# A change to a kernel

A Trainium2 kernel in raw Bass. Each change is traced through the code before it is run; then its result is given, and at the end why.

## The inputs

From the reference program:

~~~python
D_MODEL = 2048
BATCH = 1
SEQ = 512
DEPTH = 1
CTX_LEN = 256
GRID_W = 64
N_DIR = 2
D_MIX = D_MODEL
SSD_WIDTH = D_MIX // 2
GDN_WIDTH = D_MIX - SSD_WIDTH
SSD_HEAD_DIM = 64
SSD_HEADS = SSD_WIDTH // SSD_HEAD_DIM
SSD_GROUPS = 2
SSD_HEADS_PER_GROUP = SSD_HEADS // SSD_GROUPS
SSD_STATE = 128
SSD_CONV_DIM = SSD_WIDTH + 2 * SSD_GROUPS * SSD_STATE
GDN_HEAD_DIM = 128
GDN_HEADS = GDN_WIDTH // GDN_HEAD_DIM
GDN_CONV_DIM = 3 * GDN_WIDTH
CONV_K = 5
CHUNK = 128
EPS = 1e-6
OFF_XBC = D_MIX
OFF_DT = OFF_XBC + SSD_CONV_DIM
OFF_QKV = OFF_DT + N_DIR * SSD_HEADS
OFF_BETA = OFF_QKV + GDN_CONV_DIM
OFF_ALPHA = OFF_BETA + N_DIR * GDN_HEADS
IN_DIM = OFF_ALPHA + N_DIR * GDN_HEADS
DEPTH_2 = 2
N_MEM = 256
W_MEM = D_MODEL // 4
W_CONV = (D_MODEL - W_MEM) // 2
W_DIFF = D_MODEL - W_MEM - W_CONV
W_MIX = W_CONV + W_DIFF + W_MEM
CONV_GROUP_DIM = 128
CONV_GROUPS = W_CONV // CONV_GROUP_DIM
CONV_WIDTH = 3
DIFF_V_DIM = 128
DIFF_HALF_DIM = 64
MEM_HEAD_DIM = 128
def setup_inputs(seed=0):
    out = dict(first_inputs(seed))
    for name, value in second_inputs(seed + 1).items():
        if name != "x":
            out[name + "_2"] = value
    return out
def setup_inputs(seed=0):
    import zlib
    import numpy as np
    out = dict(_drawn_inputs(seed))
    spreads = {}
    factors = {'c_ctx': 3.634,
     'b_ada': 3.205,
     'conv_ssd_b': 5.177,
     'ssd_d': 3.224,
     'ssd_norm_w': 2.763,
     'gdn_norm_w': 4.775,
     'conv_b_2': 6.095,
     'diff_q_norm_g_2': 7.679,
     'diff_k_norm_g_2': 8.0,
     'lambda_k2_2': 5.373,
     'diff_head_norm_g_2': 7.5,
     'mem_norm_g_2': 8.0,
     'mem_q_norm_g_2': 8.0,
     'mem_k_norm_g_2': 8.0}
    for name, (base, spread) in spreads.items():
        noise = np.random.default_rng([zlib.crc32(name.encode()), seed]).standard_normal(out[name].shape)
        drawn = base * np.exp(spread * noise) if base else spread * noise
        out[name] = jnp.asarray(drawn.astype(out[name].dtype))
    for name, factor in factors.items():
        out[name] = (out[name] * factor).astype(out[name].dtype)
    return out
~~~

## The kernel

This version passes the check below. Parts that the changes do not touch are left out, as marked.

~~~python
import numpy as np
import concourse.bass as bass
from concourse import mybir
from contextlib import ExitStack
F32 = mybir.dt.float32
F32R = mybir.dt.float32r
BF16 = mybir.dt.bfloat16
ACT = mybir.ActivationFunctionType
ALU = mybir.AluOpType
AX = mybir.AxisListType
P = 128
D = 2048
KT = D // P
LAT, CTX = 512, 256
TOK = LAT + CTX
# ... lines 16 to 18 left out
SSD_W, SSD_H, SSD_P, SSD_N, SSD_G = 1024, 16, 64, 128, 2
GDN_W, GDN_H = 1024, 8
# ... lines 21 to 26 left out
LCH, CCH = LAT // P, CTX // P
NCH = LCH + CCH
SCAN = ([LCH + c for c in range(CCH)] + list(range(LCH)),
        [LCH + c for c in range(CCH)][::-1] + list(range(LCH))[::-1])
BETA0, ALPHA0 = 2 * SSD_H, 2 * SSD_H + 2 * GDN_H
# ... lines 32 to 40 left out
NLEVEL = 7
# ... lines 42 to 97 left out
    def sb(self, name, shape, dt=F32):
        return self.ctx.enter_context(self.nc.sbuf_tensor(f"{self.name}_{name}", shape, dt))
# ... lines 100 to 104 left out
def bc(ap, n, at):
    v = ap.unsqueeze(at)
    shape = list(v.shape)
    shape[at] = n
    return v.to_broadcast(shape)
# ... lines 110 to 114 left out
    for rows in ROWS:
# ... lines 116 to 129 left out
def front(nc, dr, cols, c_lat, ident, x_sb, rs, unit_stage, unit_loaded, obuf, kv_stored):
    UK, UN, DEEP, SLOTS = 2, KT // 2, 6, 4
    NB, NK, LEAD, AHEAD = 2 * D // 512, LAYERS * 2 * W_MEM // 512, 4, 6
# ... lines 133 to 157 left out
        rows = ph.sb("rows", [4, 2, 512])
# ... lines 159 to 163 left out
        turned, mst = ph.pb("turned"), ph.pb("mst")
# ... lines 165 to 305 left out
                def take(b):
                    dve.wait_ge(unit_done, last_of["a", b] + 1)
                    if b >= 2:
                        dve.wait_ge(mod_turned, b - 1)
                    dve.tensor_copy(rows[:, b % 2, :], acc[b % 2][0:4, :]).then_inc(row_ready, 1)
# ... lines 311 to 380 left out
Q_NA, Q_EA, Q_ETOT, Q_DT, Q_DTEND = range(5)
Q_BETA, Q_NEA, Q_BEND = Q_DT, Q_DT, Q_DTEND
NQ = 5
W_UK = 4
W_U = KT // W_UK
W_DEEP, W_LEAD = 5, 3
# ... lines 387 to 394 left out
    for t, (kind, n) in enumerate(W_TILES):
# ... lines 396 to 407 left out
def project_and_scan(nc, dr, cols, c_lat, x, stage, w_loaded, wg, kv_stored, tq, ident):
    UK, DEEP, SLOTS, OB = W_UK, W_DEEP, 4, 3
    GW, HG = SSD_W // SSD_G, SSD_H // SSD_G
    W = NCH * NSMALL
    tile_no = {tile: t for t, tile in enumerate(W_TILES)}
    LEAD = W_LEAD
# ... lines 414 to 482 left out
        lg, a, tot = (area[:, 8 * TOK + n * W:8 * TOK + (n + 1) * W] for n in range(3))
        cum = area[:, 8 * TOK + 3 * W:8 * TOK + 3 * W + 3 * P].rearrange("p (n q) -> p n q", n=3)
        E = area[:, 0:2048].rearrange("p (j d c q) -> p j d c q", j=2, d=2, c=LCH)
# ... lines 486 to 508 left out
        turned, taken, cb_done, cb_taken = ph.sem("turned"), ph.sem("taken"), ph.sem("cb_done"), ph.sem("cb_taken")
# ... lines 510 to 958 left out
                def take(e):
                    kind, n, part = e
                    dve.wait_ge(turned, turn_no[e] + 1)
                    if kind == "y":
                        dve.wait_ge(evacuated, tile_no["z", n] + 1)
                        dve.tensor_tensor(zt[:, n % 4, :], tb[:], zt[:, n % 4, :], ALU.mult).then_inc(taken, 1)
                        return
                    c0, nch = (0, LCH) if part == 0 else (LCH, CCH)
                    dst = b_tok[:, c0:c0 + nch, :] if kind == "b" else x_tok[:, c0:c0 + nch, n % 4 * P:(n % 4 + 1) * P]
                    dve.tensor_copy(dst, tb[:, 0:nch * P].rearrange("p (c e) -> p c e", c=nch)).then_inc(taken, 1)
# ... lines 969 to 1062 left out
def gdn(nc, dr, cols, tq, ident):
    HG = 4
    NG = GDN_H // HG
    GW = HG * P
    LV = NLEVEL - 1
# ... lines 1068 to 1083 stand in the diff
        if i + 1 < NG:
# ... lines 1085 to 1094 stand in the diff
        return divmod(s, NCH)
    def lat_before(s):
        i, t = split_step(s)
        return i * LCH + max(0, t - CCH)
# ... lines 1099 to 1103 left out
    with Phase(nc, "gdn") as ph:
        qT, kT, vT = ph.sb("qT", [P, HG, LAT]), ph.sb("kT", [P, HG, TOK]), ph.sb("vT", [P, HG, TOK])
        zT = ph.sb("zT", [P, HG, LAT])
        sk, sq = ph.sb("sk", [P, HG, LAT]), ph.sb("sq", [P, HG, LAT])
        k_tok, v_tok = ph.sb("k_tok", [P, NCH, GW]), ph.sb("v_tok", [P, NCH, GW])
        kk, kq = ph.sb("kk", [P, NCH, GW]), ph.sb("kq", [P, LCH, GW])
        E = ph.sb("E", [P, 2, HG, NCH, P])
# ... lines 1111 to 1120 stand in the diff
        PT, V, X, Y = ([ph.pb(f"{n}{d}") for d in range(2)] for n in ("PT", "V", "X", "Y"))
        def two(name):
            return [ph.sem(f"{name}{d}") for d in range(2)]
        c_loaded, eps_ready, tt_zeroed = ph.sem("c_loaded"), ph.sem("eps_ready"), ph.sem("tt_zeroed")
# ... lines 1125 to 1128 left out
        kc_root, kl_root, q_root = (ph.sem(n) for n in ("kc_root", "kl_root", "q_root"))
        kc_unit, kl_unit, q_unit = (ph.sem(n) for n in ("kc_unit", "kl_unit", "q_unit"))
        item_done, item_a, item_d = ph.sem("item_done"), ph.sem("item_a"), ph.sem("item_d")
        es_ready, at_ready, a1_ready, tb0_ready, attn_ready = (two(n) for n in ("es_ready", "at_ready", "a1_ready", "tb0_ready", "attn_ready"))
        pm_done, q_ready, t0_ready, upd_done, ev_done = (two(n) for n in ("pm_done", "q_ready", "t0_ready", "upd_done", "ev_done"))
        tb_ready = two("tb_ready")
        ks_done, qs_done, r_ready, y_done, vp_ready, vn_ready = (
            two(n) for n in ("ks_done", "qs_done", "r_ready", "y_done", "vp_ready", "vn_ready"))
        ds_done, av_done, s_ready, oq_done, o_done = (two(n) for n in ("ds_done", "av_done", "s_ready", "oq_done", "o_done"))
        o_zeroed, osq_ready, var_ready, std_ready, o_normed = (ph.sem(n) for n in ("o_zeroed", "osq_ready", "var_ready", "std_ready", "o_normed"))
        stored = ph.sem("stored")
        def per_head(ap):
            return ap.rearrange("p (h e) -> p h e", h=HG)
        def narrow(h):
            return slice(h * HALF, (h + 1) * HALF)
        def narrow_t(h):
            return slice(BW + h * HALF, BW + (h + 1) * HALF)
        def late(d):
            return slice((1 - d) * HALF, (2 - d) * HALF)
        def across(rows):
            return HALVES[1 - HALVES.index(rows)]
        def q_rows(rows, v):
            return across(rows) if v >= 2 else rows
        def new_tt_rows(rows, v):
            return rows if v == LV - 1 else across(rows)
        def early(d):
            return slice(d * HALF, (d + 1) * HALF)
        def block_at(h, part):
            return slice(h * P + part.start, h * P + part.stop)
        def col(q, i, c, d, h, first, n=1):
            at = i * HG + first + d * GDN_H + h
            return tq[:, q, c, at:at + n]
        def wait_taken(eng, e):
            eng.wait_ge(item_d if e[1] in ON_DVE else item_a, taken_no[e])
# ... lines 1163 to 1169 left out
        with nc.Block() as block:
            @block.sync
            def _(sp):
                def rows(src, i, at):
                    return src[at + i * GW:at + (i + 1) * GW, :].rearrange("(k p) t -> p k t", p=P)
                def load_ctx(i):
                    if i:
                        for d in range(2):
                            sp.wait_ge(ks_done[d], 1 + (i - 1) * (NCH - 1))
                        sp.wait_ge(item_done, item_no[i - 1, "kk", 5] + 1)
                        sp.wait_ge(item_done, item_no[i - 1, "k", 5] + 1)
                    sp.dma_start(kT[:, :, LAT:TOK], rows(dr.kvT, i, 0)[:, :, LAT:TOK]).then_inc(kc_loaded, 16)
                    for d in range(2):
                        if i:
                            sp.wait_ge(es_ready[d], (i - 1) * NCH + 2)
                        at = ALPHA0 + d * GDN_H + i * HG
# ... lines 1186 to 1192 stand in the diff
                        if i:
                            sp.wait_ge(attn_ready[d], LCH * i)
                            sp.wait_ge(es_ready[d], NCH * i)
                        at = ALPHA0 + d * GDN_H + i * HG
                        sp.dma_start(lat_part(d), dr.arow[at:at + HG, 0:LAT].partition_broadcast(P)).then_inc(el_loaded, 16)
                    if i:
                        for d in range(2):
                            sp.wait_ge(ks_done[d], (NCH - 1) * i)
                        sp.wait_ge(item_done, item_no[i - 1, "kq", 2] + 1)
                    sp.dma_start(kT[:, :, 0:LAT], rows(dr.kvT, i, 0)[:, :, 0:LAT]).then_inc(kl_loaded, 16)
# ... lines 1203 to 1230 left out
            def _(pool):
                for d in range(2):
                    op = pool.memset(TT[:, d], 0.0)
                op.then_inc(tt_zeroed, 1)
                pool.wait_ge(c_loaded, 64)
                def decayed(s):
                    i, t = split_step(s)
                    for d in range(2):
                        c = chunk(s, d)
                        if c >= LCH:
# ... lines 1241 to 1260 stand in the diff
                decayed(0)
                begin(0)
                for s in range(STEPS):
# ... lines 1264 to 1282 stand in the diff
                    i, kind, c = e
                    n = item_no[e]
                    bank = Y[n % 2]
                    if n >= 2:
                        wait_taken(pe, order[n - 2])
# ... lines 1288 to 1307 left out
                    if kind in ("v", "k", "kk", "kq"):
                        for h in range(HG):
                            out, at = bank[:, h * P:(h + 1) * P], slice(c * P, (c + 1) * P)
                            if kind in ("v", "k"):
# ... lines 1312 to 1356 stand in the diff
                        mm = pe.matmul(bank[:, h * P:(h + 1) * P], lhs(h), rhs[:, h * P:(h + 1) * P], start=True, stop=True)
                    mm.then_inc(sem, 1)
                def scan(d, s, part):
# ... lines 1360 to 1362 left out
                    if part == 1 and t:
                        pe.wait_ge(s_ready[d], states_before(s))
                        pe.wait_ge(o_done[d], lat_before(s))
                        heads_product(X[d], lambda h: kT[:, h, at], S[:, d, :], ks_done[d])
                    if part == 2 and lat:
                        pe.wait_ge(r_ready[d], s + 1)
# ... lines 1369 to 1375 stand in the diff
                            pe.wait_ge(o_done[d], lat_before(s))
                        heads_product(X[d], lambda h: TT[:, d, s % 2, h * P:(h + 1) * P], r[:, d, :], y_done[d])
                    if part == 4 and t < NCH - 1:
                        pe.wait_ge(vp_ready[d], states_before(s) + 1)
                        if lat:
                            pe.wait_ge(vn_ready[d], lat_before(s) + 1)
                        wait_taken(pe, (i, "k", c))
                        heads_product(X[d], lambda h: k_tok[:, c, h * P:(h + 1) * P], vp[:, d, :], ds_done[d])
                    if part == 5 and lat:
                        pe.wait_ge(vn_ready[d], lat_before(s) + 1)
# ... lines 1386 to 1417 stand in the diff
            def _(act):
                act.wait_ge(eps_ready, 1)
                def take(e):
# ... lines 1421 to 1423 left out
                    bank = Y[item_no[e] % 2]
                    act.wait_ge(item_done, item_no[e] + 1)
                    if kind in ("v", "k"):
# ... lines 1427 to 1430 left out
                        op = act.activation(item_target(e), bank[:], ACT.Copy)
                    if kind == "cs":
                        op = act.activation(sk[:, 2 * c:2 * c + 2, 0:CTX], bank[:].rearrange("p (h t) -> p h t", h=2), ACT.Ln, bias=eps[:, 1:2])
                    if kind == "ks":
# ... lines 1435 to 1457 stand in the diff
                        act.wait_ge(kl_unit, 2 * i)
                    act.activation(sk[:, :, 0:CTX], kT[:, :, LAT:TOK], ACT.Square).then_inc(kc_squared, 1)
                def root_ctx(i):
                    act.drain()
                    act.activation(sk[:, :, 0:CTX], sk[:, :, 0:CTX], ACT.Exp, scale=-0.5).then_inc(kc_root, 1)
                def decay_ctx(i, d):
                    act.wait_ge(ec_shifted[d], i + 1)
                    act.activation(ctx_part(d), ctx_part(d), ACT.Exp).then_inc(ec_ready[d], 1)
                def decay_lat(i, d, half):
                    act.wait_ge(el_shifted[d], i + 1)
                    part = lat_part(d)[:, PAIRS[half], :]
                    act.activation(part, part, ACT.Exp).then_inc(el_ready[d], 1)
                def square_k(i, half):
                    act.wait_ge(kl_loaded, 16 * (i + 1))
                    act.wait_ge(kc_unit, i + 1)
                    act.activation(sk[:, PAIRS[half], :], kT[:, PAIRS[half], 0:LAT], ACT.Square).then_inc(kl_squared, 1)
                def square_q(i, half):
                    act.wait_ge(q_loaded, 16 * (i + 1))
                    if i:
                        act.wait_ge(q_unit, 2 * i)
                    act.activation(sq[:, PAIRS[half], :], qT[:, PAIRS[half], :], ACT.Square).then_inc(q_squared, 1)
                def root(t, half, sem):
                    act.drain()
                    act.activation(t[:, PAIRS[half], :], t[:, PAIRS[half], :], ACT.Exp, scale=-0.5).then_inc(sem, 1)
                def square_o(i, n, half):
                    for d in range(2):
                        act.wait_ge(o_done[d], LCH * i + (3 if n < 2 else LCH))
                    if i:
                        act.wait_ge(o_normed, LCH * i)
                    for h in range(HG)[PAIRS[half]]:
                        op = act.activation(osq[:], o[:, ENDS[n], h * P:(h + 1) * P], ACT.Square, accum_out=var[:, n * HG + h:n * HG + h + 1])
                        act.drain()
                    op.then_inc(osq_ready, 1)
                def root_o(i, first, last):
                    act.wait_ge(var_ready, i * LCH + last)
# ... lines 1493 to 1547 stand in the diff
                    take(e)
                root_ctx(0)
                for d in range(2):
                    decay_ctx(0, d)
                for e in first_items[2:]:
# ... lines 1553 to 1571 stand in the diff
                            square_o(NG - 1, n, half)
                    root_o(NG - 1, 2 * pair, 2 * pair + 2)
            @block.vector
            def _(dve):
# ... lines 1576 to 1579 left out
                def take(e):
                    i, kind, c = e
                    if kind not in ON_DVE:
# ... lines 1583 to 1588 stand in the diff
                        dve.scalar_tensor_tensor(out=zT[:, c, :], in0=bank[:], scalar=cols[:, COL["gdn_norm_w"]:COL["gdn_norm_w"] + 1],
                                                 in1=zT[:, c, :], op0=ALU.mult, op1=ALU.mult).then_inc(item_d, 1)
                        return
                    if kind == "kq" and i:
                        for d in range(2):
                            dve.wait_ge(attn_ready[d], LCH * i)
                    dve.tensor_copy(item_target(e), bank[:]).then_inc(item_d, 1)
# ... lines 1596 to 1600 left out
                def shift_ctx(i, n):
                    d, h = divmod(n, HG)
                    if n == 0:
                        dve.wait_ge(ec_loaded, 32 * (i + 1))
                    op = shift(i, d, h, range(LCH, NCH))
                    if h == HG - 1:
                        op.then_inc(ec_shifted[d], 1)
                def shift_lat(i, n):
                    d, h = divmod(n, HG)
                    if n == 0:
                        dve.wait_ge(el_loaded, 32 * (i + 1))
                    op = shift(i, d, h, range(LCH))
                    if h == HG - 1:
                        op.then_inc(el_shifted[d], 1)
# ... lines 1615 to 1621 left out
                def unit_q(i, half):
                    dve.wait_ge(q_root, 2 * i + half + 1)
                    part = PAIRS[half]
                    dve.tensor_tensor(qT[:, part, :], qT[:, part, :], sq[:, part, :], ALU.mult).then_inc(q_unit, 1)
                def weighted(s, d, heads):
                    i, t = split_step(s)
                    c = chunk(s, d)
                    if heads[0] == 0:
                        wait_taken(dve, (i, "kk", c))
                        dve.drain()
# ... lines 1632 to 1662 stand in the diff
                    lat = c < LCH
                    tiles = [(h, slice(h * P, (h + 1) * P)) for h in range(HG)]
# ... lines 1665 to 1713 left out
                def normalise(n):
                    c = ENDS[n]
                    dve.tensor_tensor(per_head(o[:, c, :]), per_head(o[:, c, :]), bc(var[:, n * HG:(n + 1) * HG], P, 2), ALU.mult).then_inc(o_normed, 1)
                for n in range(2 * HG):
                    shift_ctx(0, n)
                unit_ctx(0)
                for e in first_items:
# ... lines 1721 to 1769 stand in the diff
                    normalise(first)
                    normalise(first + 1)
                for e in last_items:
# ... lines 1773 to 1783 left out
LEAD_TILES, LEAD_K = 4, 4
# ... lines 1785 to 1793 left out
UK = KT // 2
# ... lines 1795 to 1804 left out
        for j, (t, half) in enumerate(UNITS):
# ... lines 1806 to 1821 left out
def layers(nc, dr, cols, c_lat, ident, rs, x, x_rs):
    NQ_ALL = LAYERS * NU
    NG = D // 512
# ... lines 1825 to 1829 left out
    DEEP, SLOTS, LEAD = 4, 4, 3
# ... lines 1831 to 1840 left out
        for t, (kind, _) in enumerate(TILES):
# ... lines 1842 to 1848 left out
        at = [(7, "mk", 0), (11, "mk", 1)]
# ... lines 1850 to 1855 left out
        for beat, kind, n in sorted(at):
# ... lines 1857 to 1866 left out
        at = [(7, "mv", 0), (8, "mv", 1)]
# ... lines 1868 to 1871 left out
        for beat, kind, n in sorted(at):
# ... lines 1873 to 1887 left out
        qs, ks, vT = four[:, 0, :], four[:, 1, :], four[:, 2, :]
# ... lines 1889 to 1896 left out
        PT = room[:, 5120:6144].rearrange("p (j k q) -> p j k q", j=2, k=LCH)
        sq = room[:, 6144:7168].rearrange("p (j t) -> p j t", j=2)
# ... lines 1899 to 1908 left out
        ones, half = ph.sb("ones", [P, P]), ph.sb("half", [P, P])
# ... lines 1910 to 1925 left out
        rs_ready, mk_ready, q_ready, k_ready, mq_ready = (ph.sem(n) for n in ("rs_ready", "mk_ready", "q_ready", "k_ready", "mq_ready"))
        scored, score_read, max_ready, exp_done, p_ready = (ph.sem(n) for n in ("scored", "score_read", "max_ready", "exp_done", "p_ready"))
        turned, taken, pv_done, y_taken, y_done = (ph.sem(n) for n in ("turned", "taken", "pv_done", "y_taken", "y_done"))
# ... lines 1929 to 2712 left out
def program(nc, dr):
    with Phase(nc, "all") as whole:
        cols = whole.sb("cols", [P, NCOL])
        ident = whole.sb("ident", [P, P])
# ... lines 2717 to 2728 left out
        with Phase(nc, "stream") as ph:
            x, x_rs = ph.sb("x", [P, KT, LAT]), ph.sb("x_rs", [P, LAT])
            layers(nc, dr, cols, c_lat, ident, rs, x, x_rs)
def kernel(**inputs):
# ... lines 2733 to 2739 stand in the diff
        a = np.ascontiguousarray(a)
        arrays[f"in_{name}_dram"] = a
# ... lines 2742 to 2752 left out
~~~

## The check

Each version is built for the chip and then run in the instruction-level simulator with its race detector on. The run must end, and the outputs must be finite and agree with the reference within bounds. A version can fail by a data race, a semaphore race, a deadlock, NaN or inf, wrong values, a read of memory that it has not written, or a refusal by the build. The simulator fills memory that was never written with NaN and refuses most reads of bytes that still belong to an earlier tile.

## Change 1, to the kernel above

~~~diff
--- before.py
+++ after.py
@@ -1068,16 +1068,23 @@
     BW = HG * HALF
     HALVES = (slice(0, HALF), slice(HALF, P))
     STEPS = NG * NCH
-    ITEMS = {(0, 0): [("v", 4), ("v", 5)], (0, 1): [("k", 4), ("k", 5)], (0, 2): [("v", 0), ("v", 1)], (0, 3): [("v", 2), ("v", 3)],
-             (0, 4): [("ks", h) for h in range(4)], (0, 5): [("qs", h) for h in range(4)],
-             (1, 1): [("kk", 0), ("kk", 3)], (1, 2): [("kk", 1), ("kk", 2)],
-             (1, 3): [("k", 0), ("k", 1)], (1, 4): [("k", 2), ("k", 3)],
-             (1, 5): [("kq", 0), ("kq", 3)], (1, 6): [("kq", 1), ("kq", 2)]}
-    EARLY = {(4, 0): [("cs", 0), ("cs", 1)], (4, 4): [("kk", 4)], (4, 5): [("kk", 5)]}
-    FINISH = {(2, 1): [("o", 0), ("o", 1)], (2, 2): [("o", 2), ("o", 3)]}
+    SLOTS = range(1, LV)
+    NS = LV - 1
+    ITEMS = {(0, 1): [("v", 4), ("v", 5)], (0, 2): [("k", 4), ("k", 5)], (0, 3): [("v", 0)],
+             (0, 4): [("ks", 0), ("ks", 1)], (0, 5): [("ks", 2), ("ks", 3)],
+             (1, 1): [("qs", h) for h in range(4)], (1, 2): [("kk", 0), ("kk", 3)], (1, 3): [("kk", 1), ("kk", 2)],
+             (1, 4): [("k", 0), ("k", 3)], (1, 5): [("kq", 0), ("kq", 3)],
+             (2, 1): [("kq", 1), ("kq", 2)], (2, 4): [("v", 3)], (2, 5): [("v", 1), ("v", 2)],
+             (3, 1): [("k", 1)], (3, 2): [("k", 2)]}
+    EARLY = {(4, 1): [("cs", 0), ("cs", 1)], (4, 4): [("kk", 4)], (4, 5): [("kk", 5)]}
+    FINISH = {(2, 2): [("o", 0), ("o", 1)], (2, 3): [("o", 2), ("o", 3)]}
+    SHIFTS = ({(0, 1): (0, 1), (0, 2): (2, 3), (0, 3): (4, 5), (0, 4): (6, 7)},
+              {(0, 1): (2,), (0, 2): (3,), (0, 3): (4, 5), (0, 4): (6,), (0, 5): (7,)})
+    SHIFTS_NEXT = {(5, 4): (0,), (5, 5): (1,)}
+    CTX_SHIFTS = {(2, 4): (0,), (2, 5): (1,), (3, 1): (2,), (3, 2): (3,), (3, 3): (4,), (3, 4): (5,), (3, 5): (6, 7)}
     ENDS = (1, 2, 0, 3)
     PAIRS = (slice(0, 2), slice(2, 4))
-    ON_DVE = ("kk", "kq", "o")
+    ON_DVE = ("kk", "kq", "o", "lg")
     def items_at(s, v):
         i, t = divmod(s, NCH)
         out = [(i,) + e for e in ITEMS.get((t, v), ())]
@@ -1085,10 +1092,15 @@
             out += [(i + 1,) + e for e in EARLY.get((t, v), ())]
         if i:
             out += [(i - 1,) + e for e in FINISH.get((t, v), ())]
+        if s and v == 1:
+            out += [(s - 1, "lg", 0)]
         return out
+    def last_update(s, v):
+        return [(s - 1, "lu", 0)] if s and v == 2 else []
     first_items = [(0,) + e for v in sorted(EARLY) for e in EARLY[v]]
+    last_levels = [(STEPS - 1, "lg", 0), (STEPS - 1, "lu", 0)]
     last_items = [(NG - 1,) + e for v in sorted(FINISH) for e in FINISH[v]]
-    order = first_items + [e for s in range(STEPS) for v in range(NLEVEL) for e in items_at(s, v)] + last_items
+    order = first_items + [e for s in range(STEPS) for v in SLOTS for e in last_update(s, v) + items_at(s, v)] + last_levels + last_items
     item_no = {e: n for n, e in enumerate(order)}
     taken_no = {e: sum((f[1] in ON_DVE) == (e[1] in ON_DVE) for f in order[:n + 1]) for n, e in enumerate(order)}
     def split_step(s):
@@ -1111,10 +1123,12 @@
         neg, strict = ph.sb("neg", [P, 2, P]), ph.sb("strict", [P, 2, P])
         level = ph.sb("level", [P, 2, LV, HALF])
         ones = ph.sb("ones", [P, P])
-        AT = ph.sb("AT", [P, 2, 2, GW])
+        AT = ph.sb("AT", [P, 2, 3, GW])
         TU, Q = ph.sb("TU", [P, 2, 2, 2 * BW]), ph.sb("Q", [P, 2, BW])
+        QL = ph.sb("QL", [P, BW])
         TT = ph.sb("TT", [P, 2, 2, GW])
-        attn, r, vn, vp, S = (ph.sb(n, [P, 2, GW]) for n in ("attn", "r", "vn", "vp", "S"))
+        attn = ph.sb("attn", [P, 2, 2, GW])
+        r, vn, vp, S = (ph.sb(n, [P, 2, GW]) for n in ("r", "vn", "vp", "S"))
         o = ph.sb("o", [P, LCH, GW])
         var, osq = ph.sb("var", [P, LCH * HG]), ph.sb("osq", [P, P])
         eps = ph.sb("eps", [P, 2])
@@ -1186,7 +1200,7 @@
                         sp.dma_start(ctx_part(d), dr.arow[at:at + HG, LAT:TOK].partition_broadcast(P)).then_inc(ec_loaded, 16)
                 def load_v(i):
                     if i:
-                        sp.wait_ge(item_done, item_no[i - 1, "v", 3] + 1)
+                        sp.wait_ge(item_done, item_no[i - 1, "v", 2] + 1)
                     sp.dma_start(vT[:], rows(dr.kvT, i, GDN_W)).then_inc(v_loaded, 16)
                 def load_lat(i):
                     for d in range(2):
@@ -1241,20 +1255,20 @@
                             pool.wait_ge(ec_ready[d], i + 1)
                         else:
                             pool.wait_ge(el_ready[d], 2 * i + 2)
-                        if s >= 2:
-                            pool.wait_ge(pm_done[d], (s - 1) * NLEVEL)
-                        pool.tensor_tensor(per_head(AT[:, d, s % 2, :]), E[:, d, :, c, :], bc(strict[:, d, :], HG, 1), ALU.mult)\
+                        if s >= 3:
+                            pool.wait_ge(item_done, item_no[s - 3, "lg", 0] + 1)
+                        pool.tensor_tensor(per_head(AT[:, d, s % 3, :]), E[:, d, :, c, :], bc(strict[:, d, :], HG, 1), ALU.mult)\
                             .then_inc(es_ready[d], 1)
                 def begin(s):
                     for d in range(2):
-                        at = per_head(AT[:, d, s % 2, :])
+                        at = per_head(AT[:, d, s % 3, :])
                         pool.wait_ge(at_ready[d], s + 1)
                         pool.tensor_tensor(at, at, bc(ident[:], HG, 1), ALU.add).then_inc(a1_ready[d], 1)
                         pool.drain()
                         if s >= 2:
-                            pool.wait_ge(y_done[d], s - 1)
+                            pool.wait_ge(item_done, item_no[s - 2, "lg", 0] + 1)
                         for rows in HALVES:
-                            op = pool.tensor_tensor(per_head(TU[rows, d, s % 2, BW:2 * BW]), per_head(AT[rows, d, s % 2, :])[:, :, rows],
+                            op = pool.tensor_tensor(per_head(TU[rows, d, s % 2, BW:2 * BW]), per_head(AT[rows, d, s % 3, :])[:, :, rows],
                                                     bc(level[rows, 1 - d, 0, :], HG, 1), ALU.mult)
                         op.then_inc(tb0_ready[d], 1)
                         pool.drain()
@@ -1264,19 +1278,20 @@
                     i, t = split_step(s)
                     if s + 1 < STEPS:
                         decayed(s + 1)
-                    if t == CCH:
-                        if i:
-                            pool.wait_ge(item_done, item_no[i - 1, "o", HG - 1] + 1)
-                        pool.memset(o[:], 0.0).then_inc(o_zeroed, 1)
                     for d in range(2):
                         c = chunk(s, d)
                         if c < LCH:
                             if t == CCH and d == 0:
                                 wait_taken(pool, (i, "kq", 2))
-                            pool.wait_ge(av_done[d], lat_before(s))
-                            pool.tensor_tensor(per_head(attn[:, d, :]), E[:, d, :, c, :], per_head(kq[:, c, :]), ALU.mult).then_inc(attn_ready[d], 1)
+                            if lat_before(s):
+                                pool.wait_ge(av_done[d], lat_before(s) - 1)
+                            pool.tensor_tensor(per_head(attn[:, d, s % 2, :]), E[:, d, :, c, :], per_head(kq[:, c, :]), ALU.mult).then_inc(attn_ready[d], 1)
                     if s + 1 < STEPS:
                         begin(s + 1)
+                    if t == CCH:
+                        if i:
+                            pool.wait_ge(item_done, item_no[i - 1, "o", HG - 1] + 1)
+                        pool.memset(o[:], 0.0).then_inc(o_zeroed, 1)
             @block.tensor
             def _(pe):
                 def item(e):
@@ -1312,45 +1327,48 @@
                                 mm = pe.transpose(out, (vT if kind == "v" else kT)[:, h, at], ident[:])
                             else:
                                 mm = pe.matmul(out, kT[:, h, at], (kT if kind == "kk" else qT)[:, h, at], start=True, stop=True)
+                    if kind == "lg":
+                        for d in range(2):
+                            pe.wait_ge(ev_done[d], (i + 1) * NS)
+                        for h in range(HG):
+                            for d in range(2):
+                                mm = pe.matmul(bank[late(d), narrow(h)], AT[early(d), d, i % 3, block_at(h, late(d))],
+                                               TU[early(d), d, i % 2, narrow(h)], start=True, stop=True)
+                    if kind == "lu":
+                        wait_taken(pe, (i, "lg", 0))
+                        for d in range(2):
+                            pe.wait_ge(tb_ready[d], (i + 1) * NS)
+                        for h in range(HG):
+                            for d in range(2):
+                                mm = pe.matmul(bank[early(d), narrow(h)], QL[late(d), narrow(h)], TT[late(d), d, i % 2, block_at(h, late(d))],
+                                               start=True, stop=True)
                     if kind == "o":
                         for n in range(LCH):
                             mm = pe.transpose(bank[:, n * P:(n + 1) * P], o[:, n, c * P:(c + 1) * P], ident[:])
                     mm.then_inc(item_done, 1)
                 def grow(d, s, v):
-                    if v == 0:
-                        pe.wait_ge(a1_ready[d], s + 1)
-                        pe.wait_ge(q_ready[d], s * LV)
-                    elif v == 1:
+                    if v == 1:
                         pe.wait_ge(t0_ready[d], s + 1)
-                    else:
-                        pe.wait_ge(ev_done[d], s * LV + v - 1)
+                        pe.wait_ge(q_ready[d], s * NS)
+                    pe.wait_ge(ev_done[d], s * NS + v - 1)
                     for h in range(HG):
-                        if v == LV:
-                            mm = pe.matmul(PT[d][late(d), narrow(h)], AT[early(d), d, s % 2, block_at(h, late(d))], TU[early(d), d, s % 2, narrow(h)],
+                        for rows in HALVES:
+                            mm = pe.matmul(PT[d][q_rows(rows, v), narrow(h)], AT[rows, d, s % 3, block_at(h, rows)], TU[rows, d, s % 2, narrow(h)],
                                            start=True, stop=True)
-                            continue
-                        for rows in HALVES:
-                            right = ident[rows, rows] if v == 0 else TU[rows, d, s % 2, narrow(h)]
-                            mm = pe.matmul(PT[d][q_rows(rows, v), narrow(h)], AT[rows, d, s % 2, block_at(h, rows)], right, start=True, stop=True)
                     mm.then_inc(pm_done[d], 1)
                 def update(d, s, v):
-                    pe.wait_ge(q_ready[d], s * LV + v)
+                    pe.wait_ge(q_ready[d], s * NS + v)
                     if v == 1:
                         pe.wait_ge(tb0_ready[d], s + 1)
-                    pe.wait_ge(ev_done[d], s * LV + v - 1)
-                    pe.wait_ge(tb_ready[d], s * (LV - 1) + v - 1)
-                    if v == LV:
-                        for h in range(HG):
-                            mm = pe.matmul(V[d][early(d), narrow(h)], Q[late(d), d, narrow(h)], TT[late(d), d, s % 2, block_at(h, late(d))],
-                                           start=True, stop=True)
-                    else:
-                        for h in range(HG):
-                            for rows in HALVES:
-                                q = q_rows(rows, v)
-                                pe.matmul(PT[d][rows, narrow_t(h)], TU[q, d, s % 2, narrow_t(h)], Q[q, d, narrow(h)], start=True, stop=True)
-                            for rows in HALVES:
-                                q = q_rows(rows, v)
-                                mm = pe.matmul(V[d][new_tt_rows(rows, v), narrow(h)], Q[q, d, narrow(h)], TU[q, d, s % 2, narrow_t(h)], start=True, stop=True)
+                    pe.wait_ge(ev_done[d], s * NS + v - 1)
+                    pe.wait_ge(tb_ready[d], s * NS + v - 1)
+                    for h in range(HG):
+                        for rows in HALVES:
+                            q = q_rows(rows, v)
+                            pe.matmul(PT[d][rows, narrow_t(h)], TU[q, d, s % 2, narrow_t(h)], Q[q, d, narrow(h)], start=True, stop=True)
+                        for rows in HALVES:
+                            q = q_rows(rows, v)
+                            mm = pe.matmul(V[d][new_tt_rows(rows, v), narrow(h)], Q[q, d, narrow(h)], TU[q, d, s % 2, narrow_t(h)], start=True, stop=True)
                     mm.then_inc(upd_done[d], 1)
                 def heads_product(bank, lhs, rhs, sem):
                     for h in range(HG):
@@ -1369,7 +1387,7 @@
                         heads_product(X[d], lambda h: qT[:, h, at], S[:, d, :], qs_done[d])
                     if part == 3:
                         pe.wait_ge(r_ready[d], s + 1)
-                        pe.wait_ge(ev_done[d], (s + 1) * LV)
+                        wait_taken(pe, (s, "lu", 0))
                         if lat:
                             pe.wait_ge(oq_done[d], lat_before(s) + 1)
                         if t == 0:
@@ -1386,32 +1404,33 @@
                         pe.wait_ge(attn_ready[d], lat_before(s) + 1)
                         if t < NCH - 1:
                             pe.wait_ge(s_ready[d], states_before(s) + 1)
-                        heads_product(X[d], lambda h: attn[:, d, h * P:(h + 1) * P], vn[:, d, :], av_done[d])
+                        heads_product(X[d], lambda h: attn[:, d, s % 2, h * P:(h + 1) * P], vn[:, d, :], av_done[d])
                 pe.wait_ge(c_loaded, 64)
                 for e in first_items:
                     item(e)
                 for s in range(STEPS):
-                    for v in range(NLEVEL):
-                        with_scan = s and 1 <= v <= 5
+                    for v in SLOTS:
                         grow(0, s, v)
-                        if v:
-                            if v >= 2:
-                                update(1, s, v - 1)
+                        if v >= 2:
+                            update(1, s, v - 1)
                         elif s:
-                            update(1, s - 1, LV)
-                        if with_scan:
+                            update(1, s - 1, NS)
+                        if s:
                             scan(0, s - 1, v)
-                        if v:
-                            update(0, s, v)
+                        for e in last_update(s, v):
+                            item(e)
+                        update(0, s, v)
                         grow(1, s, v)
-                        if with_scan:
+                        if s:
                             scan(1, s - 1, v)
                         for e in items_at(s, v):
                             item(e)
-                update(1, STEPS - 1, LV)
+                update(1, STEPS - 1, NS)
                 for part in range(1, 6):
                     for d in range(2):
                         scan(d, STEPS - 1, part)
+                    for e in last_levels[part - 1:part]:
+                        item(e)
                 for e in last_items:
                     item(e)
             @block.scalar
@@ -1435,23 +1454,20 @@
                         op = act.activation(sk[:, c, :], bank[:], ACT.Ln, bias=eps[:, 1:2])
                     if kind == "qs":
                         op = act.activation(sq[:, c, :], bank[:], ACT.Ln, bias=eps[:, 0:1], scale=float(P))
+                    if kind == "lu":
+                        for d in range(2):
+                            op = act.activation(per_head(TT[early(d), d, i % 2, :])[:, :, late(d)], per_head(bank[early(d), 0:BW]), ACT.Copy)
                     op.then_inc(item_a, 1)
                 def evacuate(d, s, v):
-                    act.wait_ge(upd_done[d], s * LV + v)
-                    if v < LV - 1:
-                        act.activation(TU[:, d, s % 2, 0:BW], PT[d][:, BW:2 * BW], ACT.Copy).then_inc(ev_done[d], 1)
+                    act.wait_ge(upd_done[d], s * NS + v)
+                    act.activation(TU[:, d, s % 2, 0:BW], PT[d][:, BW:2 * BW], ACT.Copy).then_inc(ev_done[d], 1)
+                    if v < NS:
                         act.activation(TU[:, d, s % 2, BW:2 * BW], V[d][:, 0:BW], ACT.Copy).then_inc(tb_ready[d], 1)
                         return
-                    elif v < LV:
-                        act.wait_ge(tt_zeroed, 1)
-                        act.activation(TU[:, d, s % 2, 0:BW], PT[d][:, BW:2 * BW], ACT.Copy).then_inc(ev_done[d], 1)
-                        for rows in HALVES:
-                            op = act.activation(per_head(TT[rows, d, s % 2, :])[:, :, rows], per_head(V[d][rows, 0:BW]), ACT.Copy)
-                        op.then_inc(tb_ready[d], 1)
-                        return
-                    else:
-                        op = act.activation(per_head(TT[early(d), d, s % 2, :])[:, :, late(d)], per_head(V[d][early(d), 0:BW]), ACT.Copy)
-                    op.then_inc(ev_done[d], 1)
+                    act.wait_ge(tt_zeroed, 1)
+                    for rows in HALVES:
+                        op = act.activation(per_head(TT[rows, d, s % 2, :])[:, :, rows], per_head(V[d][rows, 0:BW]), ACT.Copy)
+                    op.then_inc(tb_ready[d], 1)
                 def square_ctx(i):
                     act.wait_ge(kc_loaded, 16 * (i + 1))
                     if i:
@@ -1493,55 +1509,43 @@
                     part = var[:, first * HG:last * HG]
                     act.activation(part, part, ACT.Sqrt).then_inc(std_ready, last - first)
                 def at_middle(i, t, v):
-                    if i and (t, v) == (0, 1):
-                        square_o(i - 1, 0, 0)
-                    if i and (t, v) == (0, 2):
-                        square_o(i - 1, 1, 0)
-                    if (t, v) == (0, 4):
-                        square_k(i, 1)
-                    if (t, v) == (0, 5):
-                        square_q(i, 0)
-                    if (t, v) == (0, 6):
-                        root(sk, 0, kl_root)
-                    if (t, v) == (1, 0):
-                        decay_lat(i, 0, 0)
-                    if (t, v) == (1, 2):
-                        decay_lat(i, 1, 1)
-                    if (t, v) == (1, 3):
-                        root(sq, 1, q_root)
-                    if i and (t, v) == (1, 4):
-                        square_o(i - 1, 2, 1)
-                    if i and (t, v) == (1, 5):
-                        square_o(i - 1, 3, 1)
-                    if i + 1 < NG and (t, v) == (4, 1):
-                        root_ctx(i + 1)
-                    if i + 1 < NG and t == 4 and v in (4, 5):
-                        decay_ctx(i + 1, v - 4)
-                def before_items(i, t, v):
-                    if (t, v) == (0, 5):
-                        square_q(i, 1)
-                def at_end(i, t, v):
-                    if i and (t, v) == (0, 1):
-                        square_o(i - 1, 0, 1)
-                    if i and (t, v) == (0, 2):
-                        square_o(i - 1, 1, 1)
+                    if i and t == 0 and v in (1, 2):
+                        square_o(i - 1, v - 1, 0)
                     if (t, v) == (0, 3):
                         square_k(i, 0)
-                    if (t, v) == (0, 6):
-                        root(sk, 1, kl_root)
-                    if (t, v) == (1, 0):
-                        decay_lat(i, 0, 1)
+                    if (t, v) == (0, 4):
+                        square_q(i, 0)
+                    if t == 0 and v in (4, 5):
+                        decay_lat(i, 0, v - 4)
+                    if (t, v) == (0, 5):
+                        root(sk, 0, kl_root)
                     if (t, v) == (1, 1):
                         decay_lat(i, 1, 0)
+                        decay_lat(i, 1, 1)
                     if (t, v) == (1, 2):
                         root(sq, 0, q_root)
-                    if i and (t, v) == (1, 3):
-                        square_o(i - 1, 2, 0)
-                    if i and (t, v) == (1, 4):
-                        square_o(i - 1, 3, 0)
+                    if i and t == 1 and v in (3, 4):
+                        square_o(i - 1, v - 1, 0)
+                    if i + 1 < NG and (t, v) == (4, 2):
+                        root_ctx(i + 1)
+                    if i + 1 < NG and t == 4 and v in (3, 4):
+                        decay_ctx(i + 1, v - 3)
+                def at_end(i, t, v):
+                    if i and t == 0 and v in (1, 2):
+                        square_o(i - 1, v - 1, 1)
+                    if (t, v) == (0, 3):
+                        square_k(i, 1)
+                    if (t, v) == (0, 4):
+                        square_q(i, 1)
+                    if (t, v) == (0, 5):
+                        root(sk, 1, kl_root)
+                    if (t, v) == (1, 2):
+                        root(sq, 1, q_root)
+                    if i and t == 1 and v in (3, 4):
+                        square_o(i - 1, v - 1, 1)
                     if i and (t, v) == (1, 5):
                         root_o(i - 1, 0, LCH)
-                    if i + 1 < NG and (t, v) == (3, 6):
+                    if i + 1 < NG and (t, v) == (3, 5):
                         square_ctx(i + 1)
                 square_ctx(0)
                 for e in first_items[0:2]:
@@ -1553,19 +1557,21 @@
                     take(e)
                 for s in range(STEPS):
                     i, t = split_step(s)
-                    for v in range(NLEVEL):
+                    for v in SLOTS:
                         if v >= 2:
                             evacuate(1, s, v - 1)
-                        elif v == 0 and s:
-                            evacuate(1, s - 1, LV)
+                        elif s:
+                            evacuate(1, s - 1, NS)
+                        for e in last_update(s, v):
+                            take(e)
                         at_middle(i, t, v)
-                        if v:
-                            evacuate(0, s, v)
-                        before_items(i, t, v)
+                        evacuate(0, s, v)
                         for e in items_at(s, v):
                             take(e)
                         at_end(i, t, v)
-                evacuate(1, STEPS - 1, LV)
+                evacuate(1, STEPS - 1, NS)
+                for e in last_levels:
+                    take(e)
                 for pair in range(2):
                     for n in (2 * pair, 2 * pair + 1):
                         for half in range(2):
@@ -1583,6 +1589,9 @@
                         return
                     bank = Y[item_no[e] % 2]
                     dve.wait_ge(item_done, item_no[e] + 1)
+                    if kind == "lg":
+                        dve.tensor_scalar(QL[:], bank[:, 0:BW], -1.0, None, ALU.mult).then_inc(item_d, 1)
+                        return
                     if kind == "o":
                         if c == 0:
                             dve.wait_ge(z_loaded, 16 * (i + 1))
@@ -1632,31 +1641,28 @@
                         dve.wait_ge(es_ready[d], s + 1)
                     for h in heads:
                         at = slice(h * P, (h + 1) * P)
-                        op = dve.scalar_tensor_tensor(out=AT[:, d, s % 2, at], in0=AT[:, d, s % 2, at], scalar=col(Q_BETA, i, c, d, h, BETA0),
+                        op = dve.scalar_tensor_tensor(out=AT[:, d, s % 3, at], in0=AT[:, d, s % 3, at], scalar=col(Q_BETA, i, c, d, h, BETA0),
                                                       in1=kk[:, c, at], op0=ALU.mult, op1=ALU.mult)
                     if heads[-1] == HG - 1:
                         op.then_inc(at_ready[d], 1)
+                def turned(d, s):
+                    dve.wait_ge(tb0_ready[d], s + 1)
+                    dve.transpose(TU[:, d, s % 2, 0:BW], TU[:, d, s % 2, BW:2 * BW]).then_inc(t0_ready[d], 1)
                 def weighted_at(s, t, v):
                     if t == 1:
-                        if v == 3:
-                            weighted(s, 0, range(HG))
-                        if v in (4, 5):
-                            weighted(s, 1, range(HG)[PAIRS[v - 4]])
-                    elif 2 <= v <= 5:
-                        d, half = divmod(v - 2, 2)
+                        if v in (3, 4):
+                            weighted(s, v - 3, range(HG))
+                    elif v < NS:
+                        d, half = divmod(v - 1, 2)
                         weighted(s, d, range(HG)[PAIRS[half]])
+                    if v == NS:
+                        for d in range(2):
+                            turned(d, s)
                 def masked(d, s, v):
-                    dve.wait_ge(pm_done[d], s * NLEVEL + v + 1)
-                    if v == 0:
-                        dve.tensor_tensor(per_head(TU[:, d, s % 2, 0:BW]), per_head(PT[d][:, 0:BW]), bc(level[:, d, 0, :], HG, 1), ALU.mult)\
-                            .then_inc(t0_ready[d], 1)
-                        return
+                    dve.wait_ge(pm_done[d], s * NS + v)
                     if v == 1 and s:
-                        dve.wait_ge(upd_done[d], s * LV)
-                    if v < LV:
-                        dve.tensor_tensor(per_head(Q[:, d, :]), per_head(PT[d][:, 0:BW]), bc(level[:, d, v, :], HG, 1), ALU.mult).then_inc(q_ready[d], 1)
-                    else:
-                        dve.tensor_scalar(Q[late(d), d, :], PT[d][late(d), 0:BW], -1.0, None, ALU.mult).then_inc(q_ready[d], 1)
+                        dve.wait_ge(upd_done[d], s * NS)
+                    dve.tensor_tensor(per_head(Q[:, d, :]), per_head(PT[d][:, 0:BW]), bc(level[:, d, v, :], HG, 1), ALU.mult).then_inc(q_ready[d], 1)
                 def scan(d, s, part):
                     i, t = split_step(s)
                     c = chunk(s, d)
@@ -1721,49 +1727,48 @@
                     take(e)
                 for d in range(2):
                     weighted(0, d, range(HG))
+                for d in range(2):
+                    turned(d, 0)
                 for s in range(STEPS):
                     i, t = split_step(s)
-                    for v in range(NLEVEL):
-                        with_scan = s and 1 <= v <= 5
+                    for v in SLOTS:
                         masked(0, s, v)
-                        if with_scan:
+                        if s:
                             scan(0, s - 1, v)
                         masked(1, s, v)
-                        if with_scan:
+                        if s:
                             scan(1, s - 1, v)
                         for e in items_at(s, v):
                             take(e)
                         if s + 1 < STEPS:
                             weighted_at(s + 1, t, v)
-                        if t == 0 and v >= 4:
-                            shift_lat(i, 2 * (v - 4))
-                            shift_lat(i, 2 * (v - 4) + 1)
-                        if (t, v) == (0, 6):
+                        for n in SHIFTS[min(i, 1)].get((t, v), ()):
+                            shift_lat(i, n)
+                        if i + 1 < NG:
+                            for n in SHIFTS_NEXT.get((t, v), ()):
+                                shift_lat(i + 1, n)
+                        if (t, v) == (0, 5):
                             unit_k(i, 0)
-                        if (t, v) == (1, 0):
+                        if (t, v) == (1, 1):
                             unit_k(i, 1)
-                            shift_lat(i, 6)
-                            shift_lat(i, 7)
                         if t == 1 and v in (3, 4):
                             unit_q(i, v - 3)
                         if i and (t, v) == (1, 5):
                             variance(i - 1, 0, LCH)
-                        if i and (t, v) == (1, 6):
+                        if i and (t, v) == (2, 1):
                             reciprocals(i - 1, 0, LCH)
-                            normalise(0)
-                            normalise(1)
-                        if i and (t, v) == (2, 0):
-                            normalise(2)
-                            normalise(3)
-                        if i + 1 < NG and t == 3:
-                            shift_ctx(i + 1, v)
-                        if i + 1 < NG and (t, v) == (4, 0):
-                            shift_ctx(i + 1, 7)
+                            for n in range(LCH):
+                                normalise(n)
+                        if i + 1 < NG:
+                            for n in CTX_SHIFTS.get((t, v), ()):
+                                shift_ctx(i + 1, n)
                         if i + 1 < NG and (t, v) == (4, 3):
                             unit_ctx(i + 1)
                 for part in range(1, 6):
                     for d in range(2):
                         scan(d, STEPS - 1, part)
+                    for e in last_levels[part - 1:part]:
+                        take(e)
                 for first in (0, 2):
                     variance(NG - 1, first, first + 2)
                     reciprocals(NG - 1, first, first + 2)
@@ -2733,7 +2738,7 @@
     import types as _types
     import concourse.bacc as _bacc
     from concourse.bass_utils import run_bass_kernel_spmd as _run
-    nc = _bacc.Bacc("TRN2", target_bir_lowering=False, num_devices=1)
+    nc = _bacc.Bacc("TRN2", target_bir_lowering=False, num_devices=1, dynamic_dma_scratch_size=8192)
     arrays, dr = {}, {}
     laid_out = {name: inputs[name] for name in INPUTS} | front_inputs(inputs)
     for name, a in laid_out.items():
~~~

### Trace

1. Hunks in order.
- Tables: slots become v = 1..5 (`SLOTS`, `NS = 5`); items are respread; items `lg` and `lu` are added per step.
- Buffers: `AT` gets 3 slots, `attn` 2, and `QL` is new.
- `load_v` waits on item `v` 2.
- Pool: `decayed`, `begin` and `attn` waits change; the `o` memset moves after `begin`.
- PE: level 0 and level LV leave `grow`/`update`; `lg`/`lu` use the Y banks; part 3 waits on `lu`.
- ACT: `evacuate` ends at NS, with `lu` taken into `TT`.
- DVE: `turned` transposes `TU`, `lg` goes to `QL`, shifts move.
- Build: DMA scratch becomes 8192.

2. Space in `gdn`, per partition.
- q/k/v/z 40960; sk, sq 16384; k_tok, v_tok 24576; kk, kq 20480; E 24576: 126976.
- neg/strict 2048, level 3072 (HALF 64), ones 512, AT 12288, TU 8192, Q 2048, QL 1024, TT 8192, attn 8192, r/vn/vp/S 16384, o 8192, small 584: 70728.
- Sum 197704. ident adds 512; tq, at 5·6·64·4 bytes if NSMALL is 64, adds 7680: 205896.
- With 224 KiB active and 8192 of scratch the limit is 221184, leaving about 15 KiB for `cols` and the unprinted resident tiles. Growth is 9216 against 8192 freed, so the net loss is 1024 bytes. The sizes of `cols`, `rs` and `c_lat` are left out; nothing printed shows an overflow.

3. Level 0 by transpose: does a block transpose equal the removed product? The old path formed AT^T through the identity, masked by `level[:, d, 0]`. The new one masks AT with `level[rows, 1 - d, 0]`, then runs `dve.transpose(TU[..., 0:BW], TU[..., BW:2 * BW])`. The Trainium skill's VectorE page says the transpose works on independent 32×32 blocks. TU is [128, 256], both divisible by 32; each head has 64 columns, and rows 0-31 meet columns 0-31, rows 32-63 meet 32-63, likewise in the upper half. The first level should pair adjacent rows, so nonzeros stay in diagonal 32×32 blocks and in-place block transposition is the full one. The mask contents are left out; the seven-level doubling over 128 rows fits this.

4. The PE wait on `a1_ready` is gone: who orders AT's added identity? Pool adds it, drains, writes TU and increments `tb0_ready`; DVE waits `tb0_ready` ≥ s+1 and increments `t0_ready`; `grow` at v = 1 waits `t0_ready` ≥ s+1. The drain and this chain close it.

5. Counts per step. pm, q, upd, ev and tb each rise 5 times (tb: four at v < NS, one at NS).
- s=0, v=1: `grow` needs t0 1, q 0, ev 0; DVE needs pm 1; `update` needs q 1, tb0 1, ev 0, tb 0.
- s=6, v=3: `grow` needs ev 33-1=32; `update` needs q 33, ev 32, tb 32. `evacuate` waits upd 33.
- s=11, v=5: q 60, ev 59, tb 59. The final `lg` waits ev 60 and `lu` tb 60. All are reachable.
- For direction 1, PE issues `update(1, s, v - 1)` before `grow(1, s, v)` and ACT evacuates it first in slot v, so there is no cycle.

6. Last level. For `lg`, d=0 reads rows 0-63 and writes bank rows 64-127; d=1 does the converse. Could the row tiles collide in the bank? The PSUM page of the Trainium skill keys collisions to bank × quadrant, and the quadrants differ. DVE negates all 128 rows, all written, into `QL`. `lu` reads `QL[late(d)]` and `TT[late(d)]`, waits for `lg` taken and tb, and writes `early(d)`; ACT copies into the off-diagonal part. This equals the old V product.
- `lg(s-1)` is last in slot 1 and `lu(s-1)` first in slot 2, so they are adjacent and on different Y banks. Bank reuse waits `order[n - 2]`.
- Does `taken_no` match each engine's order? ACT takes `last_update` before items, as `order` does; DVE takes `lg` among items. The tail matches: `lg` after part 1, `lu` after part 2, before part 3's wait. ACT's skip of DVE kinds is left out.
- QL overwritten early? DVE waits `lg(s)` done, which PE issues after `lu(s-1)`, and matmuls complete in program order.

7. Buffer reuse.
- AT slot s%3 last belonged to s-3, whose final reader is `lg(s-3)`; `decayed` waits for it.
- TU slot s%2: `begin` waits `lg(s-2)`, after all updates of s-2; `turned` follows `tb0_ready`.
- TT: `evacuate(d, s, NS)` follows an update issued after the part-3 product of s-2.
- attn: at s=4, lat_before is 2, the wait is `av_done` ≥ 1, and slot 0's last use (s=2) was lat 0. At s=8 the wait is 3, and slot 0's last user, s=4, was lat 2. Both hold.

8. Does Pool block the others? In pool step s, `decayed(s+1)` needs `lg(s-2)`, issued in PE step s-1; `begin(s+1)` needs `lg(s-1)`, PE step s slot 1, and `at_ready` from DVE slots ≤ 4; `turned(s+1)` is in slot 5. At t=2 attn needs `kq` 2, DVE slot 1. The moved memset waits for `o` 3 at slot (2, 3), after `begin` has already fed slot 5. No cycle.

9. Item timing.
- kk 0,3 at (1,2), used by `weighted` at (1,3) and (1,4); kk 1,2 at (1,3), used in step 2.
- k 0,3 at (1,4), needed at (3,4); k 1,2 by (3,2), needed at (4,4). PE waits through `wait_taken`.
- v 3 at (2,4), needed in step 3; v 1,2 at (2,5), needed in step 4. The DVE wait on v is left out.
- ks 0,1 at (0,4) before `root(sk, 0)` at (0,5); qs at (1,1) before both roots at (1,2), then `unit_q`, then kq at (1,5).
- `load_v` names v 2, the last v item. `load_lat` still waits for the final ks products, issued after the late k transposes.

10. Earlier shifts. `shift_lat(1, 0)` at (5,4) waits for E, whose DMA waits `attn_ready` 4 and `es_ready` 6; Pool gives both without DVE slot (5,4), since attn at t=5 waits only `av_done` 2. `shift_ctx(1, 0)` at (2,4) needs `load_ctx`, which needs `ks_done` 1 (PE (2,1)), kk 5 and k 5. Could `load_v(1)`, now held until (2,5), stand before `load_ctx(1)` on the SP queue? That would deadlock; the call order is left out, while the definitions list `load_ctx` first. The q load's place is equally unseen. `decay_lat` finds its shifts done: d=0 at (0,2), d=1 by (0,5).

11. Finishing `o`. Squares at (0,1), (0,2), (1,3), (1,4); variance (1,5); root end of (1,5); normalise (2,1); items (2,2), (2,3); then the memset, and the scan that adds to `o` follows in step 3. Ordered.

12. Weighing: no printed line fails. Remaining risks are the unseen SP call order, unseen resident tiles and the transpose form. The riskiest new access is `turned` writing TU that `lg(s-2)` read; it closes at `pool.wait_ge(item_done, item_no[s - 2, "lg", 0] + 1)`. The forecast is a pass.

Verdict before the run: it passes the check (chance of passing: 75 in 100).

### Result

The version passed the check. It also gave the right result on a Trainium2 chip.

## Why change 1 passed

A near version failed with a data race:

~~~text
PsumBankConflict: PSUM bank conflict (core 0): Activation READ(gdn_PT0) and the earlier PE WRITE(gdn_PT0) both use PSUM bank 0, partitions 0-31, and nothing orders them: the earlier instruction is PE instruction #5510 and engine Activation is only synchronized with PE instructions through #5493.
Prior Instruction I-11190 :  PE Matmult out=[dt.float32@gdn_PT0_set+192:[[512, 64], [1, 64]]] in=[dt.float32@gdn_TU_set+704:[[2048, 64], [1, 64]], dt.float32@gdn_AT_set+896:[[3072, 64], [1, 64]]] start_tensor_calc=True stop_tensor_calc=True tile_size=(64, 64) tile_position=(0, 0) 
[cut]
~~~

From that version to this one:

~~~diff
--- before.py
+++ after.py
@@ -1201,5 +1201,5 @@
                 def load_v(i):
                     if i:
-                        sp.wait_ge(item_done, item_no[i - 1, "v", 3] + 1)
+                        sp.wait_ge(item_done, item_no[i - 1, "v", 2] + 1)
                     sp.dma_start(vT[:], rows(dr.kvT, i, GDN_W)).then_inc(v_loaded, 16)
                 def load_lat(i):
@@ -1351,6 +1351,5 @@
                         pe.wait_ge(t0_ready[d], s + 1)
                         pe.wait_ge(q_ready[d], s * NS)
-                    else:
-                        pe.wait_ge(ev_done[d], s * NS + v - 1)
+                    pe.wait_ge(ev_done[d], s * NS + v - 1)
                     for h in range(HG):
                         for rows in HALVES:
~~~

It could most easily have broken at the step boundary in the PT banks. `evacuate(d, s - 1, NS)` reads `PT[d][:, BW:2 * BW]` on ScalarE, while `grow(d, s, 1)` writes columns 0 to 255 of that same bank. In the new code `pe.wait_ge(ev_done[d], s * NS + v - 1)` covers v = 1 as well, where it demands s·5: the previous step's last PT read.

The near version kept that wait under `else`. Its v = 1 waited only for `t0_ready` and `q_ready`, and neither follows that read: `begin(s)` behind `t0_ready` waits for `lg` of s − 2. `lg` of s − 1 does wait for `ev_done`, but is issued after `grow`.

The message fits. Output at `PT0_set+192`, partitions 0-31 with tile position (0, 0), `TU_set+704` and `AT_set+896` are direction 0, head 3, TU slot 1, AT slot 1, level 1, so step 1 or 7. The reader is `evacuate(0, s - 1, NS)`: in the printed ScalarE code only `evacuate` reads `PT0`, its earlier calls are behind the `ev_done` waits of levels 2 to 5, and its later ones wait for an update issued after this write.

The old kernel was protected by the level it removed: `grow(d, s - 1, LV)` and `update(d, s - 1, LV)` both waited for `ev_done` of level LV − 1, the last ScalarE read of PT, and preceded the next step's `grow`.

The rule is the PSUM skill page's: two engines may not touch one bank × quadrant together, even at disjoint columns. The message applies it.

The trace in hindsight. The forecast was right. The trace, however, never tested the decisive pair. Step 5 counts `ev_done` only for reachability and takes v = 1 at s = 0, where the wait is for 0; at s = 1 it is for 5. Step 6 applies the bank × quadrant rule only to the row tiles of the Y banks, and step 12 ranks a TU reuse as riskiest.

Step 2's unseen resident tiles, step 3's unseen masks, step 6's unseen ACT skip, step 9's unseen v wait and step 10's unseen SP call order rested on left-out lines. The pass settles that the build fits and the run ends with right values, and the chip run agrees on the result.

To carry over. When a change removes a matmul stage, list the semaphore waits it carried and check, at each step boundary, that the next TensorE write into a PSUM bank still waits for the last ScalarE read of that bank, disjoint columns included.
